# A change to a kernel

A Trainium2 kernel in raw Bass. Each change is traced through the code before it is run; then its result is given, and at the end why.

## The inputs

From the reference program:

~~~python
D_MODEL = 1024
BATCH = 1
SEQ = 256
DEPTH = 1
GDN_HEADS = 4
GDN_HEAD_DIM = 128
MLSTM_HEADS = 4
MLSTM_HEAD_DIM = 128
GDN_W = GDN_HEADS * GDN_HEAD_DIM
MLSTM_W = MLSTM_HEADS * MLSTM_HEAD_DIM
CONV_WIDTH = 4
GDN_CHUNK = 64
MLSTM_CHUNK = 64
PROJ_SIZES = (3 * GDN_W, GDN_W, GDN_HEADS, GDN_HEADS,
              2 * MLSTM_W, MLSTM_W, MLSTM_W, MLSTM_HEADS, MLSTM_HEADS)
PROJ_DIM = sum(PROJ_SIZES)
MEM_TOKENS = 256
XA_HEADS = 4
XA_HEAD_DIM = D_MODEL // XA_HEADS
PEER_HEADS = 8
PEER_N_KEYS = 128
PEER_N_EXPERTS = PEER_N_KEYS * PEER_N_KEYS
PEER_TOPK = 16
PEER_HALF = 128
PEER_QUERY_DIM = 2 * PEER_HALF
PEER_BLOCK = 128
NORM_EPS = 1e-6
DEPTH_2 = 2
N_A_LAYERS = DEPTH_2 // 2
N_B_LAYERS = DEPTH_2 - N_A_LAYERS
DN_ALPHA = (2.0 * DEPTH_2) ** 0.25
DN_BETA = (8.0 * DEPTH_2) ** -0.25
LN_EPS = 1e-5
FFN_DIM = int(math.ceil(8 * D_MODEL / 3 / 256)) * 256
SGU_HIDDEN = 4 * D_MODEL
SGU_HALF = SGU_HIDDEN // 2
SGU_GROUPS = 8
SGU_GROUP_DIM = SGU_HALF // SGU_GROUPS
def setup_inputs(seed=0):
    out = dict(first_inputs(seed))
    for name, value in second_inputs(seed + 1).items():
        if name != "x":
            out[name + "_2"] = value
    return out
def setup_inputs(seed=0):
    import zlib
    import numpy as np
    out = dict(_drawn_inputs(seed))
    spreads = {}
    factors = {'norm_mix_w': 5.847,
     'gdn_norm_w': 8.0,
     'mlstm_i_bias': 23.307,
     'mlstm_norm_w': 54.413,
     'norm_xa_w': 8.0,
     'norm_mem_w': 8.0,
     'norm_ffn_w': 64.0,
     'norm_final_w': 24.575,
     'rel_table_2': 3.962,
     'sgu_ln_g_2': 8.0,
     'sgu_ln_b_2': 51.489,
     'sgu_b_s_2': 4.709,
     'cmp_b1_2': 24.497}
    for name, (base, spread) in spreads.items():
        noise = np.random.default_rng([zlib.crc32(name.encode()), seed]).standard_normal(out[name].shape)
        drawn = base * np.exp(spread * noise) if base else spread * noise
        out[name] = jnp.asarray(drawn.astype(out[name].dtype))
    for name, factor in factors.items():
        out[name] = (out[name] * factor).astype(out[name].dtype)
    return out
~~~

## The kernel

This version passes the check below. Parts that the changes do not touch are left out, as marked.

~~~python
from contextlib import ExitStack, contextmanager
import numpy as np
import concourse.bass as bass
from concourse import mybir
F32 = mybir.dt.float32
U32 = mybir.dt.uint32
F32R = mybir.dt.float32r
ALU = mybir.AluOpType
ACT = mybir.ActivationFunctionType
AX_X = mybir.AxisListType.X
P = 128
D = 1024
SEQ = 256
TILES = SEQ // P
DC = D // P
COLS = 256
SLOT = DC * COLS
RING = 3
BUFFERS = 3
# ... lines 20 to 23 left out
HD = 128
CHUNK = 64
NCHUNK = SEQ // CHUNK
GW = HEADS * HD
# ... lines 28 to 30 left out
KEYS = 128
# ... lines 32 to 81 left out
class Signals:
    def __init__(self, nc, ctx, size):
        self.pools = [[ctx.enter_context(nc.semaphore(f"stage_{'even' if n == 0 else 'odd'}_{m}"))
                       for m in range(size)] for n in range(2)]
        self.stage = 0
        self.taken = 0
    def new(self):
        self.taken += 1
        return self.pools[self.stage % 2][self.taken - 1]
    def next_stage(self):
        self.stage += 1
        self.taken = 0
# ... lines 94 to 97 left out
class Weights:
    def __init__(self, ring, loaded, used):
        self.ring, self.loaded, self.used = ring, loaded, used
        self.segments = []
        self.count = 0
        self.issued = 0
        self.taken = 0
        self.hold = 1 << 30
# ... lines 106 to 113 left out
    def slot(self, g):
        return self.ring[:, g % RING, :]
# ... lines 116 to 128 left out
    def issue(self, sp, end):
        end = min(end, self.count)
        while self.issued < end:
            g = self.issued
            start, units, sources = [s for s in self.segments if s[0] <= g][-1]
            per = len(sources)
            body = RING // per
            u, k = divmod(g - start, per)
            last = min(start + units * per, end)
            turns = (last - g) // RING
            if k == 0 and per == RING and turns >= 3 and g >= RING:
                with sp.Fori(0, turns) as i:
                    for b in range(body):
                        for kk in range(per):
                            at = g + b * per + kk
                            self._one(sp, at, sources[kk], u + b + body * i, at // RING + i)
                self.issued += turns * RING
            else:
                self._one(sp, g, sources[k], u, g // RING)
                self.issued += 1
class Split:
    def __init__(self, k, ctx, name, shape):
        self.hi = k.sb(ctx, name + "_hi", shape, F32R)
        self.lo = k.sb(ctx, name + "_lo", shape, F32R)
    def at(self, *index):
        return self.hi[index], self.lo[index]
class Splitter:
    def __init__(self, k, ctx, g0, buffers=BUFFERS):
        self.k, self.g0, self.buffers = k, g0, buffers
        self.parts = k.split_parts
        if self.parts is None:
            self.parts = k.sb(ctx, "split_slots", [P, buffers, 2, SLOT], F32R)
        self.begun = 1 if k.begun == g0 else 0
        self.before = k.before
        self.high_done = k.sig.new()
        self.eaten = k.sig.new()
    def buffer(self, n):
        return (self.g0 + n) % self.buffers
    def high(self, act, n, i=0, per=0):
# ... lines 168 to 170 left out
        act.wait_ge(self.k.w.loaded[g % RING], 16 * (g // RING + per // RING * i + 1))
        if n >= self.buffers:
            act.wait_ge(self.eaten, n - self.buffers + 1 + per * i)
        elif self.before:
            act.wait_ge(*self.before.splits_eaten)
        for half in range(2):
            p = slice(half * SLOT // 2, (half + 1) * SLOT // 2)
            act.activation(self.parts[:, b, 0, p], self.k.w.slot(g)[:, p], ACT.Copy).then_inc(self.high_done, 1)
    def low(self, dve, n, i=0, per=0):
        if n < self.begun:
            return
        g, b = self.g0 + n, self.buffer(n)
        for half in range(2):
            p = slice(half * SLOT // 2, (half + 1) * SLOT // 2)
            dve.wait_ge(self.high_done, 2 * (n - self.begun) + half + 1 + 2 * per * i)
            ins = dve.tensor_tensor(self.parts[:, b, 1, p], self.k.w.slot(g)[:, p], self.parts[:, b, 0, p].bitcast(F32),
                                    ALU.subtract)
        ins.then_inc(self.k.w.used[g % RING], 1)
    def ready(self, pe, n, i=0, per=0):
        g = self.g0 + n
        pe.wait_ge(self.k.w.used[g % RING], g // RING + per // RING * i + 1)
    def panel(self, n):
        return [self.parts[:, self.buffer(n), q, :].rearrange("p (c n) -> p c n", c=DC) for q in range(2)]
    def rows(self, n):
        return [self.parts[:, self.buffer(n), q, :].rearrange("p (r n) -> p r n", r=2) for q in range(2)]
# ... lines 196 to 203 stand in the diff
    def highs(self, act):
        for half in range(2):
            self.high(act, half)
    def lows(self, dve):
        for half in range(2):
# ... lines 209 to 221 stand in the diff
    def __init__(self, splits_eaten, highed=None, written=None, banks_read=(), parts=None, turn=None):
        self.splits_eaten, self.highed, self.written, self.banks_read = splits_eaten, highed, written, banks_read
        self.parts, self.turn = parts, turn
        self.waited = 0
    def rows_high(self, pe):
        for signal, value in self.banks_read:
            pe.wait_ge(signal, value)
        if self.highed:
            pe.wait_ge(*self.highed)
    def rows_low(self, pe):
        if self.written:
            pe.wait_ge(*self.written)
    def part(self, pe, m, i):
        if m == 0 and i == 0:
            for signal, value in self.banks_read:
                pe.wait_ge(signal, value)
        value = self.parts(m, i)
        if value > self.waited:
            self.waited = value
            pe.wait_ge(self.written[0], value)
def high_first(pe, before, out, operands, x_on_right):
    started = []
    def banks():
# ... lines 245 to 288 left out
def passes(pe, out, left, right, start, stop):
    (lh, ll), (rh, rl) = left, right
    pe.matmul(out, lh, rh, start=start, stop=False)
    pe.matmul(out, lh, rl, start=False, stop=False)
    return pe.matmul(out, ll, rh, start=False, stop=stop)
def split_high(act, dst, src, scale=1.0):
    return act.activation(dst, src, ACT.Copy, scale=scale)
def split_low(dve, dst, src, hi, scale=1.0):
    return dve.scalar_tensor_tensor(dst, src, scale, hi.bitcast(F32), ALU.mult, ALU.subtract)
class Program:
    def __init__(self, nc, ctx, a):
        self.nc, self.ctx, self.a = nc, ctx, a
        self.names = {}
        self.split_parts = None
        self.begun = None
        self.open = None
        self.before = None
        self.gains_free = None
        self.sig = Signals(nc, ctx, 68)
        ring = self.sb(ctx, "ring", [P, RING, SLOT])
        loaded = [ctx.enter_context(nc.semaphore(f"slot_loaded_{r}")) for r in range(RING)]
        used = [ctx.enter_context(nc.semaphore(f"slot_used_{r}")) for r in range(RING)]
        self.w = Weights(ring, loaded, used)
        self.x = self.sb(ctx, "x_natural", [P, TILES, D])
        self.xT = Split(self, ctx, "x_transposed", [P, DC, SEQ])
        self.ident = self.sb(ctx, "ident", [P, P])
# ... lines 315 to 320 stand in the diff
        self.bias_spread = ctx.enter_context(nc.semaphore("bias_spread"))
        self.table_landed = ctx.enter_context(nc.semaphore("bias_table_landed"))
        self.masks_landed = ctx.enter_context(nc.semaphore("masks_landed"))
        self.boot = ctx.enter_context(nc.semaphore("booted"))
        self.psum = ctx.enter_context(nc.psum_tensor("banks", [P, 8, 512], F32))
    def sb(self, ctx, name, shape, dt=F32):
        self.names[name] = self.names.get(name, 0) + 1
        if self.names[name] > 1:
            name = f"{name}_{self.names[name]}"
        return ctx.enter_context(self.nc.sbuf_tensor(name, shape, dt))
    @contextmanager
    def lasting_splits(self):
        with ExitStack() as ctx:
            self.split_parts = self.sb(ctx, "split_slots", [P, BUFFERS, 2, SLOT], F32R)
            yield
            self.split_parts = None
    @contextmanager
    def joined_stages(self):
        self.sig.next_stage()
        with self.nc.Block() as block:
            self.open, self.before = block, None
            @block.gpsimd
# ... lines 343 to 354 left out
    def stream(self, sp):
        self.w.issue(sp, min(self.w.taken + RING, self.w.hold))
# ... lines 357 to 362 left out
def use_slot(pe, k, g, turn=None):
    pe.wait_ge(k.w.loaded[g % RING], 16 * ((g // RING if turn is None else turn) + 1))
def used_slot(engine, k, g, turn=None):
    engine.wait_ge(k.w.used[g % RING], (g // RING if turn is None else turn) + 1)
def linker(engine, step):
    count = [0]
    def link(ins):
        count[0] += 1
        ins.then_inc(step, 1)
        engine.wait_ge(step, count[0])
    return link
# ... lines 374 to 377 left out
class Begun:
    def __init__(self, k):
        self.x_landed = [k.sig.new() for _ in range(TILES)]
        self.ident_landed, self.gain_landed, self.cols_landed, self.ones_landed, self.zeroed = (k.sig.new() for _ in range(5))
        self.high, self.written = (k.sig.new() for _ in range(2))
def begin_program(k, begun, gain, bias, padded):
# ... lines 384 to 386 left out
    def _(sp):
        for i in range(TILES):
            sp.dma_start(k.x[:, i, :], a["x"][0][i * P:(i + 1) * P, :]).then_inc(begun.x_landed[i], 16)
        sp.dma_start(gain, a["norm_mix_w"].partition_broadcast(P).rearrange("p a d -> p (a d)")).then_inc(begun.gain_landed, 16)
        k.w.issue(sp, RING)
        sp.dma_start(k.cols[:, :], a["parameter_columns"]).then_inc(begun.cols_landed, 16)
        sp.dma_start(k.ones[:, :], consts[:, C_ONES, :]).then_inc(begun.ones_landed, 16)
    @block.scalar
    def _(act):
        act.dma_start(k.ident[:, :], consts[:, C_IDENT, :]).then_inc(begun.ident_landed, 16)
    @block.vector
    def _(dve):
        dve.memset(k.eps[:, 0:1], EPS).then_inc(k.boot, 1)
        dve.memset(k.eps[:, 1:2], LN_EPS).then_inc(k.boot, 1)
        dve.memset(padded[:, :, 0:3], 0.0).then_inc(begun.zeroed, 1)
        dve.memset(bias.table[32:33, :], NEG).then_inc(begun.zeroed, 1)
COL_MIX, COL_XA, COL_MEM, COL_FFN, COL_CONV, COL_B1 = 0, 8, 16, 24, 32, 112
def turn_chunks(pe, k, src, tile, ready, first=0, normed=None, own=range(8)):
    for c in own:
        if normed is not None and c % 4 == 0:
            pe.wait_ge(normed, 2 * tile + c // 4 + 1)
        ins = pe.transpose(k.psum[:, first + 2 * tile + c // 4, c % 4 * P:(c % 4 + 1) * P], src[:, c * P:(c + 1) * P],
# ... lines 409 to 417 stand in the diff
    warm = k.sb(ctx, "unused_root", [P, 1])
    squared, rooted, recip, normed, banks = (k.sig.new() for _ in range(5))
    highs, lows = split_turned(k, 4, k.xT, banks, begun.high, begun.written)
    begin = Beginning(k)
    @block.scalar
    def _(act):
        act.wait_ge(k.boot, 2)
        act.activation(warm[:, :], k.eps[:, 0:1], ACT.Sqrt)
        for i in range(TILES):
            act.wait_ge(begun.x_landed[i], 16)
            act.activation(xn[:, i, :], k.x[:, i, :], ACT.Square, accum_out=stat[:, 0, i:i + 1]).then_inc(squared, 1)
            act.wait_ge(squared, i + 1)
            act.activation(stat[:, 1, i:i + 1], stat[:, 0, i:i + 1], ACT.Sqrt, bias=k.eps[:, 0:1], scale=1.0 / D
                           ).then_inc(rooted, 1)
        highs(act, 0, 2)
        begin.highs(act)
        highs(act, 2, 4)
    @block.vector
    def _(dve):
        for i in range(TILES):
            dve.wait_ge(rooted, i + 1)
            dve.reciprocal(stat[:, 2, i:i + 1], stat[:, 1, i:i + 1]).then_inc(recip, 1)
            if i == 0:
                dve.wait_ge(begun.gain_landed, 16)
            dve.wait_ge(recip, i + 1)
            for n in range(2):
                own = slice(n * D // 2, (n + 1) * D // 2)
                dve.scalar_tensor_tensor(xn[:, i, own], k.x[:, i, own], stat[:, 2, i:i + 1], gain[:, own],
                                         ALU.mult, ALU.mult).then_inc(normed, 1)
# ... lines 447 to 458 left out
def split_turned(k, first, dst, banks, high, written):
    def highs(act, at=0, end=4):
        for b in range(at, end):
            act.wait_ge(banks, b + 1)
            split_high(act, dst.hi[bank_part(b)], bank4(k, first + b)).then_inc(high, 1)
    def lows(dve, at=0, end=4):
        for b in range(at, end):
            dve.wait_ge(high, b + 1)
            split_low(dve, dst.lo[bank_part(b)], bank4(k, first + b), dst.hi[bank_part(b)]).then_inc(written, 1)
    return highs, lows
def split_banks(k, first, dst, banks, high, written):
    def highs(act):
        for b in range(4):
            act.wait_ge(banks, b + 1)
            split_high(act, dst.hi[:, 2 * b:2 * b + 2, :], bank2(k, first + b)).then_inc(high, 1)
    def lows(dve):
        for b in range(4):
            dve.wait_ge(high, b + 1)
            split_low(dve, dst.lo[:, 2 * b:2 * b + 2, :], bank2(k, first + b), dst.hi[:, 2 * b:2 * b + 2, :]
                      ).then_inc(written, 1)
# ... lines 479 to 481 left out
def panels(k, items, small=None, along=None):
# ... lines 483 to 485 left out
    with ExitStack() as ctx, k.stage() as block:
        split = Splitter(k, ctx, g0)
        act_read, dve_read, narrow_landed, narrow_high, narrow_low, narrow_done = (k.sig.new() for _ in range(6))
        read = ((act_read, len(by_act) + (1 if small else 0)), (dve_read, len(by_dve)))
# ... lines 490 to 534 left out
        def _(act):
# ... lines 536 to 545 left out
            for m in range(len(items)):
                if m + BUFFERS < len(items):
                    split.high(act, m + BUFFERS)
                if m in by_act:
                    func, scale = items[m][3], items[m][4]
# ... lines 551 to 622 left out
        own = slice(i * P, (i + 1) * P)
        for half in range(2):
# ... lines 625 to 632 left out
        added = k.sig.new()
# ... lines 634 to 661 left out
        sq = k.sb(ctx, "qk_squares", [P, 8, SEQ])
# ... lines 663 to 672 left out
        tapped, shaped, squared, sums, rooted, inverted, normed, scaled, gates_landed, expd, logs, cums, turned, copied, gstep = \
# ... lines 674 to 932 left out
        diag, low, up, rowexp, A, Y, W, X = (mats(n) for n in
            ("gc_diagonal", "decay_low", "decay_up", "row_exp", "A", "AtW", "inv_T", "inv"))
# ... lines 935 to 937 left out
        vs, ps, acts, pools, picked, multiplied, squared, Ys, updated = (k.sig.new() for _ in range(9))
# ... lines 939 to 1110 left out
        gain = k.sb(ctx, "head_gains", [P, HD + GW])
        vs, ps, acts, pools, landed, gained, panel_done, panel_read = (k.sig.new() for _ in range(8))
# ... lines 1113 to 1116 left out
        read, squares, gates = (s.go, s.mh), (diag, work), (s.z, s.mo)
# ... lines 1118 to 1122 left out
        def quad(bank, p=slice(0, P)):
            return k.psum[p, bank, :].rearrange("p (h d) -> p h d", h=HEADS)
        def two(bank, p=slice(0, P)):
# ... lines 1126 to 1234 left out
            def low(f):
                split.low(dve, f)
# ... lines 1237 to 1442 left out
def mixer_output(k, s, dst, gains):
    with ExitStack() as ctx, k.stage() as block:
        banks, high, written = (k.sig.new() for _ in range(3))
        gains_landed = k.sig.new()
        highs, lows = split_turned(k, 4, dst, banks, high, written)
        begin = Beginning(k)
# ... lines 1449 to 1470 left out
        k.before = Before((written, 4), (high, 4), (written, 4), parts=lambda m, i: 2 * i + m // 2 + 1)
    return gains_landed, 32
class PositionBias:
    def __init__(self, k, ctx):
        self.table = k.sb(ctx, "relative_table", [33, NH])
        self.onehot = k.sb(ctx, "bucket_onehot", [33, DISTS])
        self.rows = k.sb(ctx, "bias_by_distance", [NH, DISTS])
class MixerState:
    def __init__(self, k, ctx):
        def sb(name, shape):
            return k.sb(ctx, name, shape)
# ... lines 1482 to 1513 left out
def attend_memory(k, qT, kT, v):
    DH = D // HEADS
    scale = DH ** -0.5
    with ExitStack() as ctx, k.stage() as block:
# ... lines 1518 to 1520 left out
        scored, maxed, negated, expd, recip, scaled, turned, copied, mixed, high, written = (k.sig.new() for _ in range(11))
        highs, lows = split_banks(k, 4, k.xT, mixed, high, written)
        begin, before = Beginning(k), k.before
# ... lines 1524 to 1527 left out
        def _(pe):
# ... lines 1529 to 1543 left out
            for h in range(HEADS):
                pe.wait_ge(copied, h + 1)
                for half in range(2):
                    for m in range(2):
                        lo = h * DH + half * P
# ... lines 1549 to 1552 left out
        def _(dve):
# ... lines 1554 to 1558 left out
            for h in range(HEADS):
                dve.wait_ge(expd, 2 * (h + 1))
                dve.reciprocal(c[:, 3, 2 * h:2 * h + 2], c[:, 2, 2 * h:2 * h + 2]).then_inc(recip, 1)
                dve.wait_ge(recip, h + 1)
# ... lines 1563 to 1567 left out
        def _(act):
            act.wait_ge(*before.splits_eaten)
            begin.highs(act)
            for e in range(PAIRS):
                h, i = e // 2, e % 2
                act.wait_ge(negated, h + 1)
                act.activation(prob[:, e, :], k.psum[:, h, i * SEQ:(i + 1) * SEQ], ACT.Exp, bias=c[:, 1, e:e + 1],
                               scale=scale, accum_out=c[:, 2, e:e + 1]).then_inc(expd, 1)
            for h in range(HEADS):
                act.wait_ge(turned, h + 1)
                act.activation(probT[:, h, :, :], bank2(k, 4 + h), ACT.Copy).then_inc(copied, 1)
            highs(act)
        k.idle_pool(block)
        k.before = Before((written, 4), (high, 4), (written, 4), parts=lambda m, i: m + 1)
# ... lines 1582 to 1584 left out
def peer(k):
    with ExitStack() as ctx:
        room = ExpertRoom(k, ctx)
        k.split_parts = room.splits
        k.w.hold = k.w.taken + PEER_HEADS
        pick_and_run_experts(k, room)
        k.split_parts = None
    k.w.hold = 1 << 30
class ExpertRoom:
    def __init__(self, k, ctx):
        with ExitStack() as early:
# ... lines 1596 to 1601 stand in the diff
    def __init__(self, k, ctx):
        def sb(name, *shape, dt=F32):
            return k.sb(ctx, name, [P, *shape], dt)
        self.qT = sb("peer_q_T", HALVES, SEQ)
        self.keysT = sb("sub_keys_T", HALVES, KEYS)
        self.score = sb("key_scores", PEER_HEADS, 4, KEYS)
        self.rest = sb("scores_without_top", 4, KEYS)
        self.top = sb("top_scores", PEER_HEADS, 4, TOPK)
        self.topi = sb("top_keys_int", PEER_HEADS, 4, TOPK, dt=U32)
        self.topf = sb("top_keys", PEER_HEADS, 4, TOPK)
        self.cand = sb("candidates", TILES, TOPK, TOPK)
        self.crest = sb("candidates_without_top", TILES, TOPK * TOPK)
        self.best = sb("best", TILES, PEER_HEADS, TOPK)
        self.pos = sb("best_position", PEER_HEADS, TILES, TOPK, dt=U32)
        self.ab = sb("position_parts_int", TILES, 2, TOPK, dt=U32)
        self.abf = sb("position_parts", TILES, 2, TOPK)
        self.hit = [sb(f"position_hits_{b}", 4, TOPK, TOPK) for b in range(2)]
        self.picked = sb("picked_row_and_column", 4, PICKS)
        self.gate = sb("picked_gates", TILES, PICKS)
        self.col = sb("gate_sums", 2, TILES * PEER_HEADS)
class ExpertTiles:
    def __init__(self, k, ctx, g0):
        self.k, self.g0 = k, g0
        self.tables = [k.a["peer_u"], k.a["peer_v"][0].rearrange("(i j) d -> j i d", j=KEYS)]
        self.sixths = k.w.ring[:, :, :].rearrange("p r (f n) -> p (r f) n", f=2)
        self.hi = k.sb(ctx, "expert_hi", [P, 2, D], F32R)
        self.lo = k.sb(ctx, "expert_lo", [P, 2, D], F32R)
        self.high_done, self.low_done, self.eaten = (k.sig.new() for _ in range(3))
        self.first = 2 * ((g0 + PEER_HEADS) % RING)
# ... lines 1631 to 1634 left out
    def halves(self, n, half):
        own = slice(half * D // 2, (half + 1) * D // 2)
        return self.hi[:, n % 2, own], self.lo[:, n % 2, own]
# ... lines 1638 to 1645 left out
    def high(self, act, n, half):
        if half == 0:
            act.wait_ge(self.k.expert_landed[n % 6], 16 * (n // 6 + 1))
        if n >= 2:
            act.wait_ge(self.eaten, 2 * (n - 2) + half + 1)
        split_high(act, self.halves(n, half)[0], self.landing(n, half)).then_inc(self.high_done, 1)
    def low(self, dve, n, half):
        dve.wait_ge(self.high_done, 2 * n + half + 1)
        hi, lo = self.halves(n, half)
        split_low(dve, lo, self.landing(n, half), hi).then_inc(self.low_done, 1)
DEPTH = 47
FILL_FROM = 2
SLOT_LOWS = {(0, 1): 4, (1, 0): 5, (1, 7): 6, (1, 14): 7}
# ... lines 1659 to 1661 left out
LAST_SCATTER = KEYS - 4
# ... lines 1663 to 1667 left out
def pick_and_run_experts(k, room):
    g0 = k.w.take(PEER_HEADS)
    with ExitStack() as ctx, k.stage() as block:
        split = Splitter(k, ctx, g0)
        r = room.picks
        tiles = ExpertTiles(k, ctx, g0)
        acts = room.acts
        numbers = k.sb(ctx, "key_numbers", [P, KEYS])
        picksT = k.sb(ctx, "picks_T", [P, 3, SEQ])
        gelu = k.sb(ctx, "gelu", [P, 2, SEQ])
        with ExitStack() as early:
# ... lines 1679 to 1684 stand in the diff
        @block.sync
        def _(sp):
            sp.dma_start(numbers[:, :], k.a["constants"][:, C_IOTA * P:(C_IOTA + 1) * P]).then_inc(numbered, 16)
            sp.dma_start(r.keysT[:, :, :], k.a["peer_sub_keys"].rearrange("d (m n) -> d m n", n=KEYS)).then_inc(landed, 16)
# ... lines 1689 to 1694 stand in the diff
        def _(pe):
            def panel(m):
                if m >= 4:
                    pe.wait_ge(q_copied, m - 3)
                split.ready(pe, m)
                wh, wl = split.panel(m)
                for j in range(2):
                    own = slice(j * P, (j + 1) * P)
                    for c in range(DC):
                        ins = passes(pe, k.psum[:, m % 4, j * SEQ:(j + 1) * SEQ], (wh[:, c, own], wl[:, c, own]),
                                     k.xT.at(slice(0, P), c), c == 0, c == DC - 1)
                ins.then_inc(split.eaten, 1)
# ... lines 1707 to 1716 left out
            def u_products(m):
                if m >= 2:
                    pe.wait_ge(gelus, m - 1)
                for half in range(2):
                    pe.wait_ge(tiles.low_done, 2 * m + half + 1)
                    hi, lo = (part.rearrange("p (c n) -> p c n", c=DC // 2) for part in tiles.halves(m, half))
# ... lines 1723 to 1726 left out
                    ins.then_inc(tiles.eaten, 1)
            def turn_picks():
                pe.wait_ge(reduced, PEER_HEADS)
                for i in range(TILES):
                    for s in range(2):
                        at = (2 * s + i) * P
                        ins = pe.transpose(k.psum[:, 4, at:at + P], r.picked[:, 2 * i + s, :], k.ident[:, :])
                ins.then_inc(turned, 1)
                pe.wait_ge(vs, 5)
                for i in range(TILES):
                    ins = pe.transpose(k.psum[:, 5, i * P:(i + 1) * P], r.gate[:, i, :], k.ident[:, :])
                ins.then_inc(turned, 1)
            def scatter(g):
                pe.wait_ge(onehots, (GROUP + 1) * (g + 1))
                if g >= 4:
                    pe.wait_ge(multiplied, g - 3)
                for q in range(GROUP):
# ... lines 1744 to 1749 stand in the diff
                    pe.wait_ge(multiplied, GROUPS)
# ... lines 1751 to 1761 stand in the diff
            pe.wait_ge(landed, 16)
            for h in range(PEER_HEADS):
                scores(h)
                if h + 2 < PEER_HEADS:
                    panel(h + 2)
            for m in range(KEYS):
                u_products(m)
                if m == DEPTH + 1:
# ... lines 1770 to 1777 stand in the diff
                split.finished(act, m)
                act.activation(r.qT[:, 2 * m:2 * m + 2, :], bank2(k, m % 4), ACT.Copy).then_inc(q_copied, 1)
            def scores(h):
                act.wait_ge(scored, h + 1)
                act.activation(r.score[:, h, :, :], k.psum[:, 4 + h % 2, :].rearrange("p (a n) -> p a n", a=4),
                               ACT.Copy).then_inc(score_copied, 1)
            def activate(m):
                act.wait_ge(tiles.eaten, 2 * m + 2)
# ... lines 1786 to 1790 left out
                if seen < SEQ:
                    ins = act.activation(acts[:, m, seen:], product(m)[:, seen:], ACT.Gelu)
                ins.then_inc(gelus, 1)
            def place(g, done):
                act.wait_ge(made, g + 1)
                src = k.psum[:, g % 4, :].rearrange("p (q m) -> p m q", q=GROUP)
                act.activation(acts[:, done:, GROUP * g:GROUP * (g + 1)], src[:, done:, :], ACT.Copy).then_inc(placed, 1)
            def weights_high(m):
                if m >= 4:
                    act.wait_ge(tiles.eaten, 2 * KEYS + 2 * (m - 4) + 2)
                split_high(act, weighted[:, m % 4, 0, :], acts[:, m, :]).then_inc(w_high, 1)
# ... lines 1802 to 1813 left out
            for m in range(KEYS):
                tiles.high(act, m + 2, 0)
                activate(m)
                tiles.high(act, m + 2, 1)
                if m == DEPTH - 2:
                    act.wait_ge(vs, 2)
                    act.activation(r.gate[:, :, :].rearrange("p i n -> p (i n)"),
                                   r.best[:, :, :, :].rearrange("p i h n -> p (i h n)"), ACT.Exp).then_inc(expd, 1)
                if m == DEPTH + 1:
                    act.wait_ge(turned, 1)
                    act.activation(picksT[:, 0:2, :], bank2(k, 4), ACT.Copy).then_inc(copied, 1)
# ... lines 1825 to 1827 left out
            act.wait_ge(gated, KEYS - 1 - FIRST_SCATTER)
            for m in range(2):
                weights_high(m)
            for m in range(KEYS):
                if m + 2 < KEYS:
# ... lines 1833 to 1838 stand in the diff
            for h in range(PEER_HEADS):
                pool.wait_ge(hits, h + 1)
                part = r.hit[h % 2][:, :, :, :]
                pool.tensor_tensor(part, part, r.topf[:, h, :, :].unsqueeze(2).broadcast_to([P, 4, TOPK, TOPK]),
                                   ALU.mult).then_inc(chosen, 1)
        @block.vector
        def _(dve):
            done = [0]
            lows = [0]
            def fill(upto):
                if lows[0] < upto:
                    tiles.low(dve, lows[0] // 2, lows[0] % 2)
                    lows[0] += 1
# ... lines 1852 to 1926 left out
            for h in range(PEER_HEADS):
                most = 0 if h < FILL_FROM else 4 + per_head * (h - FILL_FROM)
                pauses = [0]
                def between():
                    slot = SLOT_LOWS.get((h, pauses[0]))
# ... lines 1932 to 1959 left out
            for m in range(FIRST_SCATTER, KEYS):
# ... lines 1961 to 1968 left out
                    multiply(g, m + 1)
            for m in range(2):
                weights_low(m)
            for m in range(KEYS):
                if m + 2 < KEYS:
# ... lines 1974 to 2022 stand in the diff
    sp.dma_start(gains[:, 1, :], k.a["ln_b_2"][layer, n].partition_broadcast(P)).then_inc(landed, 16)
class PostNorm:
    def __init__(self, k, ctx, split, gains, which, slots, final=False, squares=None, last=False):
        self.last = last
        self.k, self.split, self.gains, self.which, self.slots = k, split, gains, which, slots
        self.sq = k.sb(ctx, "centred_squares", [P, TILES, D]) if squares is None else squares
        self.stat = k.sb(ctx, "norm_stats", [P, 6, TILES])
        (self.gains_landed, self.tile_done, self.summed, self.negated, self.squared, self.rooted, self.recip, self.gained,
         self.normed, self.banks, self.highed, self.written) = (k.sig.new() for _ in range(12))
        self.begin = None if final else Beginning(k)
        self.gains_free = k.gains_free
        self.free = slots - BUFFERS
        self.halves = [slice(n * D // 2, (n + 1) * D // 2) for n in range(2)]
# ... lines 2036 to 2039 left out
    def store(self, sp):
        k = self.k
        sp.wait_ge(self.gains_landed, 32)
        if not self.begin:
            for i in range(TILES):
                sp.wait_ge(self.normed, 2 * i + 2)
                sp.dma_start(k.a["out"][0][i * P:(i + 1) * P, :], k.x[:, i, :]).then_inc(k.stored, 16)
            sp.wait_ge(k.stored, 16 * TILES)
    def low(self, dve, b):
        dst = self.k.xT
        dve.wait_ge(self.highed, b + 1)
        split_low(dve, dst.lo[bank_part(b)], bank4(self.k, 4 + b), dst.hi[bank_part(b)]).then_inc(self.written, 1)
    def high(self, act, b):
        act.wait_ge(self.banks, b + 1)
        split_high(act, self.k.xT.hi[bank_part(b)], bank4(self.k, 4 + b)).then_inc(self.highed, 1)
    def vector(self, dve):
        k, gains, stat = self.k, self.gains, self.stat
# ... lines 2057 to 2059 left out
        for i in range(TILES):
            x = k.x[:, i, :]
            dve.wait_ge(self.tile_done, i + 1)
            dve.scalar_tensor_tensor(x, x, DN_ALPHA, accumulated(k, i), ALU.mult, ALU.add,
                                     accum_out=stat[:, 0, i:i + 1]).then_inc(self.summed, 1)
# ... lines 2065 to 2079 left out
    def scalar(self, act):
        k, stat = self.k, self.stat
# ... lines 2082 to 2085 left out
        for i in range(TILES):
# ... lines 2087 to 2090 left out
            act.activation(self.sq[:, i, :], k.x[:, i, :], ACT.Square, bias=stat[:, 1, i:i + 1],
                           accum_out=stat[:, 2, i:i + 1]).then_inc(self.squared, 1)
            act.wait_ge(self.squared, i + 1)
            act.activation(stat[:, 3, i:i + 1], stat[:, 2, i:i + 1], ACT.Sqrt, bias=k.eps[:, 1:2],
                           scale=1.0 / D).then_inc(self.rooted, 1)
# ... lines 2096 to 2098 left out
    def ends(self):
        self.k.before = Before((self.tile_done, TILES), (self.highed, 4), (self.written, 4), ((self.written, 1),),
                               turn=self.turn_last)
        self.k.gains_free = self.normed
    def turn_last(self, pe, chunks):
        turn_chunks(pe, self.k, self.k.x[:, 1, :], 1, self.banks, 4, self.normed, chunks)
# ... lines 2105 to 2116 left out
    own = slice(i * P, (i + 1) * P)
    for half in range(2):
        cols = slice(half * 512, (half + 1) * 512)
        ins = passes(pe, k.psum[:, 2 * i + half, :], (aT[0][:, own], aT[1][:, own]), (w[0][:, cols], w[1][:, cols]),
                     start, stop)
# ... lines 2122 to 2165 left out
class RmsNorm:
    def __init__(self, k, ctx, split, gain, gain_landed, slots, begin):
        self.k, self.split, self.gain, self.gain_landed = k, split, gain, gain_landed
        self.xn = k.sb(ctx, "normed_rows", [P, TILES, D])
        self.stat = k.sb(ctx, "row_stats", [P, 3, TILES])
        self.warm = k.sb(ctx, "unused_root", [P, 1])
        (self.tile_done, self.added, self.squared, self.rooted, self.recip, self.normed, self.banks, self.highed,
         self.written) = (k.sig.new() for _ in range(9))
        self.begin = Beginning(k) if begin else None
        self.free = slots - BUFFERS
    def low(self, dve, b):
        dst = self.k.xT
        dve.wait_ge(self.highed, b + 1)
        split_low(dve, dst.lo[bank_part(b)], bank4(self.k, 4 + b), dst.hi[bank_part(b)]).then_inc(self.written, 1)
# ... lines 2180 to 2182 left out
    def vector(self, dve):
        k, stat = self.k, self.stat
# ... lines 2185 to 2187 left out
        def scale(i):
# ... lines 2189 to 2205 left out
    def scalar(self, act):
        k, stat = self.k, self.stat
        def squares(i):
# ... lines 2209 to 2222 left out
    def turn_last(self, pe, chunks):
        turn_chunks(pe, self.k, self.xn[:, 1, :], 1, self.banks, 4, self.normed, chunks)
# ... lines 2225 to 2233 left out
    def ends(self):
        self.k.before = Before((self.tile_done, TILES), (self.highed, 4), (self.written, 4), ((self.written, 1),),
                               turn=self.turn_last)
# ... lines 2237 to 2288 left out
        silus, gated, highs, lows = (k.sig.new() for _ in range(4))
# ... lines 2290 to 2395 left out
            def low(u, i):
                dve.wait_ge(highs, u + 1 + TURN * i)
                split_low(dve, hidden.lo[:, u % 2, :, :], act_out[:, u % 2, :, :], hidden.hi[:, u % 2, :, :]).then_inc(lows, 1)
# ... lines 2399 to 2415 left out
GATED = SGU_HALF // COLS
# ... lines 2417 to 2431 left out
        parts = k.sb(ctx, "sgu_part_stats", [P, TILES, GATED, 6])
        stat = k.sb(ctx, "sgu_stats", [P, TILES, 4])
# ... lines 2434 to 2620 left out
    def __init__(self, k, ctx):
        self.k_sel = k.sb(ctx, "k_sel_T", [P, KVG, SEQ])
        self.k_win = k.sb(ctx, "k_win_T", [P, KVG, SEQ])
        self.v_sel = k.sb(ctx, "v_sel", [P, TILES, KVG * HDIM])
        self.v_win = k.sb(ctx, "v_win", [P, TILES, KVG * HDIM])
        self.k_cmp = k.sb(ctx, "k_cmp_T", [P, KVG, 16])
        self.v_cmp = k.sb(ctx, "v_cmp", [16, KVG, HDIM])
        self.bias = k.sb(ctx, "position_bias", [P, NH, BIAS_W])
class CompressEnd:
    def __init__(self, k, ctx, s):
        self.k, self.s = k, s
        self.sums = k.sb(ctx, "cmp_hidden_sums", [KVG * NCMP, 2, COLS])
        self.hid = k.sb(ctx, "cmp_hidden", [P, 2, 2, KVG * NCMP])
        self.w2 = k.sb(ctx, "cmp_w2", [P, 2, 2, HDIM])
        self.half = [slice(0, HDIM), slice(HDIM, P)]
# ... lines 2636 to 2685 left out
        landed, panel_read, paired, blocked, summed, copied = (k.sig.new() for _ in range(6))
        half = [slice(0, HDIM), slice(HDIM, P)]
# ... lines 2688 to 2772 left out
        k.before = Before((split.eaten, SLOTS_KV), banks_read=((panel_read, SLOTS_KV), (summed, 2), (copied, 16)))
# ... lines 2774 to 2779 left out
def query_and_attend(k, s, qT, gates):
# ... lines 2781 to 2783 left out
    with ExitStack() as ctx, k.stage() as block:
# ... lines 2785 to 2800 left out
        landed, scored, biased, negmax, expd, vs, weighed, turned, copied, outs, high, written = \
            (k.sig.new() for _ in range(12))
        begin = Beginning(k)
# ... lines 2804 to 2812 left out
        def queries(pe, m, halves=range(2)):
# ... lines 2814 to 2853 left out
        def turn(pe, h):
# ... lines 2855 to 3008 left out
        def _(act):
            def exps(q):
                b = q % 3
                for i, scored_of, done in ((1, second, 1), (0, first, 2)):
                    act.wait_ge(negmax, 3 * q + done)
                    for hh in range(2):
                        for branch in range(2):
                            act.activation(scored_of[b][:, hh, branch, :], scored_of[b][:, hh, branch, :], ACT.Exp,
                                           bias=c[b][:, 0, hh, i, branch + 1:branch + 2],
                                           accum_out=c[b][:, 1, hh, i, branch + 1:branch + 2])
                act.wait_ge(negmax, 3 * q + 3)
                for hh in range(2):
                    for i in range(TILES):
                        ins = act.activation(cs[b][:, hh, i, 0:NCMP], cs[b][:, hh, i, 0:NCMP], ACT.Exp,
                                             bias=c[b][:, 0, hh, i, 0:1])
                ins.then_inc(expd, 1)
            def copy(h):
# ... lines 3026 to 3032 left out
                act.activation(cT[b][0:NCMP, :], k.psum[0:NCMP, 5, B:2 * B], ACT.Copy).then_inc(copied, 1)
            def output(j):
                act.wait_ge(outs, j + 1)
                split_high(act, k.xT.hi[:, j, :], k.psum[:, 6 + j % 2, 0:SEQ]).then_inc(high, 1)
            def queries_out(m):
                split.finished(act, m)
                act.activation(qT[:, 2 * m:2 * m + 2, :], bank2(k, 7), ACT.Copy, scale=HDIM ** -0.5).then_inc(odd_read, 1)
# ... lines 3040 to 3043 left out
            split_high(act, narrows.hi[:, :, :], narrow[:, :, :]).then_inc(narrow_high, 1)
# ... lines 3045 to 3047 left out
            for n in range(NH // 2 + 3):
# ... lines 3049 to 3053 left out
                if n == 0:
                    queries_out(1)
                    act.wait_ge(gates_turned, 1)
                    act.activation(gates[:, :, :], k.psum[:, 5, SEQ:SEQ + TILES * WIDTH].rearrange("p (i n) -> p i n", i=TILES),
                                   ACT.Copy).then_inc(narrow_read, 1)
                if n == 3:
                    queries_out(3)
                if n == NH // 2:
                    begin.highs(act)
                if n >= 3:
                    output(n - 3)
        k.idle_pool(block)
        k.before = Before((written, NH // 2), (high, NH // 2), (written, NH // 2), ((copied, 3 * NH),),
# ... lines 3067 to 3074 stand in the diff
            spatial_gating(k, gains)
        s = SharedKV(k, ctx)
        with ExitStack() as inner, k.joined_stages():
            end = CompressEnd(k, inner, s)
            swiglu(k, gains, 2)
            shared_kv(k, s, end)
# ... lines 3081 to 3130 left out
def mixer_and_memory(k):
    with ExitStack() as ctx:
        s = MixerState(k, ctx)
        with ExitStack() as core:
            bias = PositionBias(k, core)
            memT = Split(k, core, "memory_T", [P, DC, SEQ])
            with ExitStack() as inner:
# ... lines 3138 to 3140 left out
                gain, xn = rows[:, 0:D], rows[:, D:3 * D].rearrange("p (i d) -> p i d", i=TILES)
# ... lines 3142 to 3150 left out
        with ExitStack() as inner:
# ... lines 3152 to 3154 left out
            with k.joined_stages():
                landed = mixer_output(k, s, k.xT, gains)
# ... lines 3157 to 3198 left out
~~~

## The check

Each version is built for the chip and then run in the instruction-level simulator with its race detector on. The run must end, and the outputs must be finite and agree with the reference within bounds. A version can fail by a data race, a semaphore race, a deadlock, NaN or inf, wrong values, a read of memory that it has not written, or a refusal by the build. The simulator fills memory that was never written with NaN and refuses most reads of bytes that still belong to an earlier tile.

## Change 1, to the kernel above

~~~diff
--- before.py
+++ after.py
@@ -196,8 +196,8 @@
     def finished(self, engine, n, i=0, per=0):
         engine.wait_ge(self.eaten, n + 1 + per * i)
 class Beginning:
-    def __init__(self, k):
-        self.k, self.g = k, k.w.taken
+    def __init__(self, k, parts=None):
+        self.k, self.g, self.parts = k, k.w.taken, parts
         self.b = self.g % BUFFERS
         k.begun = self.g
         self.high_done = k.sig.new()
@@ -209,13 +209,15 @@
             self.low(dve, half)
     def high(self, act, half):
         k, p = self.k, slice(half * SLOT // 2, (half + 1) * SLOT // 2)
+        parts = k.split_parts if self.parts is None else self.parts
         act.wait_ge(k.w.loaded[self.g % RING], 16 * (self.g // RING + 1))
-        act.activation(k.split_parts[:, self.b, 0, p], k.w.slot(self.g)[:, p], ACT.Copy).then_inc(self.high_done, 1)
+        act.activation(parts[:, self.b, 0, p], k.w.slot(self.g)[:, p], ACT.Copy).then_inc(self.high_done, 1)
     def low(self, dve, half):
         k, p = self.k, slice(half * SLOT // 2, (half + 1) * SLOT // 2)
+        parts = k.split_parts if self.parts is None else self.parts
         dve.wait_ge(self.high_done, half + 1)
-        ins = dve.tensor_tensor(k.split_parts[:, self.b, 1, p], k.w.slot(self.g)[:, p],
-                                k.split_parts[:, self.b, 0, p].bitcast(F32), ALU.subtract)
+        ins = dve.tensor_tensor(parts[:, self.b, 1, p], k.w.slot(self.g)[:, p], parts[:, self.b, 0, p].bitcast(F32),
+                                ALU.subtract)
         if half == 1:
             ins.then_inc(k.w.used[self.g % RING], 1)
 class Before:
@@ -315,6 +317,7 @@
         self.ones = self.sb(ctx, "ones", [P, P])
         self.cols = self.sb(ctx, "parameter_columns", [P, NCOLS])
         self.eps = self.sb(ctx, "epsilons", [P, 2])
+        self.final_stat = self.sb(ctx, "final_stats", [P, 4, TILES])
         self.stored = ctx.enter_context(nc.semaphore("output_stored"))
         self.expert_landed = [ctx.enter_context(nc.semaphore(f"expert_rows_landed_{n}")) for n in range(6)]
         self.bias_stored = ctx.enter_context(nc.semaphore("bias_rows_stored"))
@@ -409,9 +412,9 @@
                            k.ident[:, :])
         if c % 4 == 3:
             ins.then_inc(ready, 1)
-def stand_in(pe, k, n):
+def stand_in(pe, k, n, bank=1):
     for _ in range(n):
-        pe.matmul(k.psum[:, 1, 0:P], k.ident[:, :], k.ones[:, :], start=True, stop=True)
+        pe.matmul(k.psum[:, bank, 0:P], k.ident[:, :], k.ones[:, :], start=True, stop=True)
 def first_norm(k, ctx, begun, xn, gain):
     block = k.open
     stat = k.sb(ctx, "row_stats", [P, 3, TILES])
@@ -1596,6 +1599,10 @@
             self.splits = k.sb(early, "split_slots", [P, BUFFERS, 2, SLOT], F32R)
             k.sb(early, "first_blocks", [P, PICKS_AT * SEQ - 2 * BUFFERS * SLOT])
             self.picks = PickRoom(k, early)
+        with ExitStack() as late:
+            self.next_splits = k.sb(late, "split_slots", [P, BUFFERS, 2, SLOT], F32R)
+            k.sb(late, "norm_gain_bias", [P, 2, D])
+            self.final_gain = k.sb(late, "final_gain", [P, D])
         self.acts = k.sb(ctx, "expert_weights", [P, KEYS, SEQ])
 PICKS_AT = 60
 class PickRoom:
@@ -1679,6 +1686,8 @@
             rows, cols = (k.sb(early, name, [P, 2, GROUP, P]) for name in ("row_onehot", "column_onehot"))
         weighted = k.sb(ctx, "weighted_split", [P, 4, 2, SEQ], F32R)
         assert PICKS_AT > FIRST_SCATTER + 2
+        begin = Beginning(k, room.next_splits)
+        gain_landed, squared = (k.sig.new() for _ in range(2))
         (landed, numbered, q_copied, scored, score_copied, found, hits, chosen, reduced, vs, expd, turned, copied,
          gelus, gated, onehots, made, placed, multiplied, w_high, w_low, v_done, added) = (k.sig.new() for _ in range(23))
         STEPS = 35
@@ -1689,6 +1698,13 @@
             k.stream(sp)
             for n in range(2 * KEYS):
                 tiles.load(sp, n)
+            sp.wait_ge(w_low, KEYS)
+            sp.dma_start(room.final_gain[:, :], k.a["norm_final_w"].partition_broadcast(P)).then_inc(gain_landed, 16)
+            sp.wait_ge(tiles.low_done, 2 * (2 * KEYS - 2))
+            k.w.issue(sp, begin.g + 1)
+            sp.wait_ge(tiles.low_done, 2 * 2 * KEYS)
+            k.w.issue(sp, begin.g + RING)
+            sp.wait_ge(gain_landed, 16)
         def product(m):
             return k.psum[:, 6 + m % 2, 0:SEQ]
         @block.tensor
@@ -1744,6 +1760,11 @@
                     ins = pe.matmul(k.psum[:, g % 4, q * P:(q + 1) * P], rows[:, g % 2, q, :], cols[:, g % 2, q, :],
                                     start=True, stop=True)
                 ins.then_inc(made, 1)
+            def v_tile(m, half, i):
+                hi, lo = tiles.halves(KEYS + m, half)
+                own = slice(i * P, (i + 1) * P)
+                return passes(pe, k.psum[:, 2 * i + half, :], (weighted[:, m % 4, 0, own], weighted[:, m % 4, 1, own]),
+                              (hi, lo), m == 0, m == KEYS - 1)
             def v_products(m):
                 n = KEYS + m
                 if m == 0:
@@ -1751,11 +1772,8 @@
                 pe.wait_ge(w_low, m + 1)
                 for half in range(2):
                     pe.wait_ge(tiles.low_done, 2 * n + half + 1)
-                    hi, lo = tiles.halves(n, half)
                     for i in range(TILES):
-                        own = slice(i * P, (i + 1) * P)
-                        ins = passes(pe, k.psum[:, 2 * i + half, :], (weighted[:, m % 4, 0, own], weighted[:, m % 4, 1, own]),
-                                     (hi, lo), m == 0, m == KEYS - 1)
+                        ins = v_tile(m, half, i)
                     ins.then_inc(tiles.eaten, 1)
             panel(0)
             panel(1)
@@ -1770,8 +1788,16 @@
                     turn_picks()
                 for g in scattered_after(m):
                     scatter(g)
-            for m in range(KEYS):
+            for m in range(KEYS - 2):
                 v_products(m)
+            for i in range(TILES):
+                for m in (KEYS - 2, KEYS - 1):
+                    pe.wait_ge(w_low, m + 1)
+                    for half in range(2):
+                        pe.wait_ge(tiles.low_done, 2 * (KEYS + m) + half + 1)
+                        ins = v_tile(m, half, i)
+                ins.then_inc(v_done, 1)
+            stand_in(pe, k, 10, 7)
         @block.scalar
         def _(act):
             def queries(m):
@@ -1833,6 +1859,15 @@
                     weights_high(m + 2)
                     for half in range(2):
                         tiles.high(act, KEYS + m + 2, half)
+                if m == KEYS // 2:
+                    act.activation(k.final_stat[:, 3, 0:1], k.eps[:, 0:1], ACT.Sqrt)
+            act.wait_ge(w_low, KEYS)
+            begin.highs(act)
+            act.wait_ge(added, 1)
+            act.activation(acts[:, 0:D // SEQ, :].rearrange("p m n -> p (m n)"), k.x[:, 0, :], ACT.Square,
+                           accum_out=k.final_stat[:, 0, 0:1]).then_inc(squared, 1)
+            act.wait_ge(squared, 1)
+            act.activation(k.final_stat[:, 1, 0:1], k.final_stat[:, 0, 0:1], ACT.Sqrt, bias=k.eps[:, 0:1], scale=1.0 / D)
         @block.gpsimd
         def _(pool):
             k.sig.clear_other(pool)
@@ -1974,49 +2009,50 @@
                     weights_low(m + 2)
                     for half in range(2):
                         tiles.low(dve, KEYS + m + 2, half)
-            dve.wait_ge(tiles.eaten, 4 * KEYS)
             for t in range(TILES):
+                begin.low(dve, t)
+                dve.wait_ge(v_done, t + 1)
                 dve.tensor_tensor(k.x[:, t, :], accumulated(k, t), k.x[:, t, :], ALU.add).then_inc(added, 1)
 def final_norm(k):
     with ExitStack() as ctx, k.stage() as block:
         gain = k.sb(ctx, "final_gain", [P, D])
-        sq = k.sb(ctx, "final_squares", [P, TILES, D])
-        stat = k.sb(ctx, "final_stats", [P, 3, TILES])
+        sq = k.sb(ctx, "final_squares", [P, D])
+        stat = k.final_stat
         banks, high, written, normed = (k.sig.new() for _ in range(4))
         highs, lows = split_turned(k, 4, k.xT, banks, high, written)
-        begin = Beginning(k)
-        landed, squares, rooted, vs = (k.sig.new() for _ in range(4))
+        squared, rooted, recip = (k.sig.new() for _ in range(3))
         @block.sync
         def _(sp):
-            sp.dma_start(gain[:, :], k.a["norm_final_w"].partition_broadcast(P)).then_inc(landed, 16)
             k.stream(sp)
+        def turn_last(pe, chunks):
+            turn_chunks(pe, k, k.x[:, 1, :], 1, banks, 4, normed, chunks)
         @block.tensor
         def _(pe):
-            for i in range(TILES):
-                turn_chunks(pe, k, k.x[:, i, :], i, banks, 4, normed)
+            stand_in(pe, k, 6)
+            turn_chunks(pe, k, k.x[:, 0, :], 0, banks, 4, normed)
+            stand_in(pe, k, 4)
+            pe.wait_ge(rooted, 1)
+            stand_in(pe, k, 4)
         @block.scalar
         def _(act):
-            for i in range(TILES):
-                act.activation(sq[:, i, :], k.x[:, i, :], ACT.Square, accum_out=stat[:, 0, i:i + 1]).then_inc(squares, 1)
-            act.wait_ge(squares, TILES)
-            act.activation(stat[:, 1, :], stat[:, 0, :], ACT.Sqrt, bias=k.eps[:, 0:1], scale=1.0 / D).then_inc(rooted, 1)
-            begin.highs(act)
+            act.activation(sq[:, :], k.x[:, 1, :], ACT.Square, accum_out=stat[:, 0, 1:2]).then_inc(squared, 1)
+            act.wait_ge(squared, 1)
+            act.activation(stat[:, 1, 1:2], stat[:, 0, 1:2], ACT.Sqrt, bias=k.eps[:, 0:1], scale=1.0 / D).then_inc(rooted, 1)
             highs(act)
         @block.vector
         def _(dve):
-            link = linker(dve, vs)
-            dve.wait_ge(rooted, 1)
-            link(dve.reciprocal(stat[:, 2, :], stat[:, 1, :]))
-            dve.wait_ge(landed, 16)
             for i in range(TILES):
+                if i == 1:
+                    dve.wait_ge(rooted, 1)
+                dve.reciprocal(stat[:, 2, i:i + 1], stat[:, 1, i:i + 1]).then_inc(recip, 1)
+                dve.wait_ge(recip, i + 1)
                 for n in range(2):
                     part = k.x[:, i, n * D // 2:(n + 1) * D // 2]
                     dve.scalar_tensor_tensor(part, part, stat[:, 2, i:i + 1], gain[:, n * D // 2:(n + 1) * D // 2],
                                              ALU.mult, ALU.mult).then_inc(normed, 1)
-            begin.lows(dve)
             lows(dve)
         k.idle_pool(block)
-        k.before = Before((written, 4), (high, 4), (written, 4), ((written, 1),))
+        k.before = Before((high, 4), (high, 4), (written, 4), turn=turn_last)
 def load_gains(k, sp, gains, landed, which):
     layer, n = divmod(which, 3)
     sp.dma_start(gains[:, 0, :], k.a["ln_g_2"][layer, n].partition_broadcast(P)).then_inc(landed, 16)
@@ -3067,8 +3103,8 @@
                           parts=lambda m, i: 2 * m + 2)
 def second_block(k):
     with ExitStack() as ctx:
+        ctx.enter_context(k.lasting_splits())
         gains = k.sb(ctx, "norm_gain_bias", [P, 2, D])
-        ctx.enter_context(k.lasting_splits())
         with k.joined_stages():
             final_norm(k)
             swiglu(k, gains, 0)
~~~

### Trace

1. Hunks in order.
 - `Beginning` takes `parts` and writes it instead of `k.split_parts`.
 - `final_stat` [P,4,2] becomes permanent (32 bytes a partition).
 - `stand_in` takes a bank.
 - `ExpertRoom` lays out `next_splits`, a gain/bias placeholder and `final_gain`, frees them, and `acts` takes the same bytes.
 - The expert stage gains `begin`, `gain_landed` and `squared`; sync gains the gain DMA and ring issues.
 - PE: `v_tile`, the last two expert pairs run tile by tile, `v_done`, ten stand-ins in bank 7.
 - ACT: a Sqrt warm-up, `begin.highs`, the square and root of tile 0.
 - DVE: `begin.low` and `v_done` replace the wait `tiles.eaten, 4 * KEYS`.
 - `final_norm`: gain DMA and `Beginning` removed, tile 1's transposes moved to `turn_last`, `k.before` rewritten.
 - `second_block`: `lasting_splits` is entered before `gains`.

2. Do the aliased addresses agree? `next_splits` takes 3·2·2048·4 = 49152 bytes, the placeholder 8192 and `final_gain` 4096, ending at 61440. `second_block` now allocates splits, gains, then `final_norm`'s `gain` in that order. `acts` is 128·256·4 = 131072 bytes and covers the range. The common base depends on callers left out; the layout itself matches.

3. Is `acts` dead when overwritten? The gain DMA follows `sp.wait_ge(w_low, KEYS)` and ACT waits `act.wait_ge(w_low, KEYS)` before `begin.highs`. The 128th weight low subtracts from `acts` after its high, so both readers are finished. `sp.wait_ge(gain_landed, 16)` precedes the stage's end, which covers the landing wait removed from `final_norm`.

4. Can the square of tile 0 hit the begun panel? It writes `acts[:, 0:4, :]`, bytes 0 to 4095, which is inside split buffer 0. The input sizes give 16 projection slots, 4 mixer output, 16 memory attention and 8 query slots: 44. Then `begin.b` = 44 % 3 = 2, bytes 32768 to 49151. The takes themselves are partly left out, but on this count the regions are disjoint.

5. Ring reuse. `first` = 2·(44 % 3) = 4. If tiles follow the sixths cyclically, tiles 252 and 253 sit in sixths 4 and 5, 254 and 255 in 0 and 1, 250 and 251 in 2 and 3. Slot 2 is loaded after `low_done` 508, which covers tiles 0 to 253; the other slots after 512. `k.stream` stopped at `hold` = 44, so issuing to 45 and then 47 continues exactly. `loaded[2]` reaches 16·15 = 240, the value `begin.high` awaits.

6. Expert products. Pairs 0 to 125 raise `eaten` to 256 + 252 = 508. The largest tile wait is 2·253 + 2 = 508 and the largest `weights_high` wait is 256 + 246 + 2 = 504. No printed wait needs the missing four increments. Tiles 254 and 255 occupy opposite buffers, so both stay live through the two passes. `v_done` 1 follows the last write of banks 0 and 1; DVE reads those while PE writes 2 and 3. The Trainium skill says matmuls complete in program order, so one increment on the last is enough.

7. Bank 7 stand-ins: the last reader of bank 7 is the activation for product 127, whose result must pass through the weight splits before `w_low` 128. That chain closes it. The DVE tail waits for `begin` halves that ACT produces without needing DVE's additions, so no cycle appears.

8. `final_norm` arithmetic. Tile 0's root was made before the stage boundary. Tile 1's in-place scaling waits `rooted`, which follows `squared`, so the square has read it. Each reciprocal is followed by `recip, i + 1`. `used[2]` was raised by `begin.low`, and `begun` equals 44 for the next splitter. These reads have writers and waits.

9. Transposes: tile 0 fills banks 4 and 5, tile 1 fills 6 and 7 in `turn_last`. For each bank, ACT's `highs` copies it and raises `high`; then DVE's `lows` waits `high, b + 1`, reads the same PSUM bank again through `split_low`, and raises `written`. So `high` = 4 says nothing about DVE's reads. DVE starts `lows` only after all four `normed` increments.

10. What protects those DVE reads from the next stage's PE writes? The old tuple ended `((written, 1),)`, its `banks_read`, which PE is to wait for before hi-operand products. The new tuple is `Before((high, 4), (high, 4), (written, 4), turn=turn_last)`, so `banks_read` is empty. `PostNorm.ends` and `RmsNorm.ends`, which also use a turn, keep the `written, 1` wait.

11. Does `swiglu` write banks 4 to 7 first? The output products use `k.psum[:, 2 * i + half, :]`, banks 0 to 3. If those sums persist through its unit loop, gate and up products need banks 4 to 7, and unit 0 would follow the repeated pattern. Those lines and most of `high_first` are left out, so the bank is inferred. `(written, 1)` fits a first product in bank 4, whose low is b = 0.

12. On that inference: ACT finishes bank 4's high, PE turns tile 1 and starts hi products in bank 4, and DVE may still be reading bank 4 for b = 0. `rows_low`'s `written, 4` gates lo-operand products, which come after the hi ones. The Trainium skill says a TensorE write and a VectorE read of one bank and quadrant collide, and that the hardware does not arbitrate. No printed line restores the order.

13. Other risks: `highs` on ACT now needs `turn_last` called from the next stage. `high_first` presumably makes that call, but its body is left out, so a hang is possible and less likely. `gain` and `sq` may be overlaid by `swiglu`; complete products follow `normed` 4 and ACT's square, so that use closes.

14. Weighing: the expert-stage aliasing, ring reloads and counts hold on the inferred slot count. The strongest fault is the lost `written, 1` wait, leaving DVE's low read of bank 4 unordered with PE's next product. The forecast is a PSUM data race, tempered by the unseen first bank and `high_first` body.

Verdict before the run: it fails with a data race (chance of passing: 35 in 100).

### Result

The version read memory that it had not written, or went out of bounds.

~~~text
RuntimeError: Attempt to read data for sbuf tensor final_gain_2 (id: 126) accessed memory that's potentially conflicting with
  - final_gain (line 333, 
~~~

## Trying a fix

The message is about `final_gain_2`: a read through it meets bytes that belong to `final_gain`; the rest is cut. `k.sb` numbers repeated names, so `ExpertRoom` makes `final_gain` and `final_norm` makes `final_gain_2`. The gain DMA writes through the first; the scaling reads through the second. Agreement of addresses, step 2, does not transfer ownership of the bytes. Moving that DMA into the expert stage set the fault off. The same slip awaits the begun panel: `begin` writes `next_splits`, while `second_block` reads a new `split_slots`. The repair must read through the writing handles and still reserve their space, as `room.splits` is used after `early` closes. Separately, step 12's unordered DVE read of bank 4 is closed by restoring `(written, 1)`.

~~~diff
--- before.py
+++ after.py
@@ -1601,7 +1601,7 @@
             self.picks = PickRoom(k, early)
         with ExitStack() as late:
-            self.next_splits = k.sb(late, "split_slots", [P, BUFFERS, 2, SLOT], F32R)
+            self.next_splits = k.next_splits = k.sb(late, "split_slots", [P, BUFFERS, 2, SLOT], F32R)
             k.sb(late, "norm_gain_bias", [P, 2, D])
-            self.final_gain = k.sb(late, "final_gain", [P, D])
+            self.final_gain = k.final_gain = k.sb(late, "final_gain", [P, D])
         self.acts = k.sb(ctx, "expert_weights", [P, KEYS, SEQ])
 PICKS_AT = 60
@@ -2016,5 +2016,6 @@
 def final_norm(k):
     with ExitStack() as ctx, k.stage() as block:
-        gain = k.sb(ctx, "final_gain", [P, D])
+        k.sb(ctx, "final_gain", [P, D])
+        gain = k.final_gain
         sq = k.sb(ctx, "final_squares", [P, D])
         stat = k.final_stat
@@ -2053,5 +2054,5 @@
             lows(dve)
         k.idle_pool(block)
-        k.before = Before((high, 4), (high, 4), (written, 4), turn=turn_last)
+        k.before = Before((high, 4), (high, 4), (written, 4), ((written, 1),), turn=turn_last)
 def load_gains(k, sp, gains, landed, which):
     layer, n = divmod(which, 3)
@@ -3105,4 +3106,5 @@
     with ExitStack() as ctx:
         ctx.enter_context(k.lasting_splits())
+        k.split_parts = k.next_splits
         gains = k.sb(ctx, "norm_gain_bias", [P, 2, D])
         with k.joined_stages():
~~~

The gain and the begun panel are now written and read through one handle each, while the new allocations only hold the space, so totals stay equal. The restored wait needs DVE's first low, which depends on tile 0's transposes and ACT's first high, not on `turn_last`, so it adds no cycle. Risks are a base address that differs in left-out callers, the unseen body of `high_first`, and a ring or race fault that the early stop hid. A pass is more likely than not. Chance of passing: 76 in 100.

The patched version passed the check.

The run confirms that reading through the writing handles clears the refusal. If the two bases agree, which rests on lines left out, the addresses read stay as they were, so for the reported fault the patch only quiets the check. The patched version was not run on a chip. Nothing of the change's prefetch is given up. That the wait `(written, 1)` closes a race rests on step 11's guess at left-out lines. No run tested that wait or the `next_splits` hunk alone, so neither is proven necessary.

## Why change 1 failed

The rule comes from the check's description: most reads of bytes that still belong to an earlier tile are refused. In the kernel before the change, `final_norm` loaded its own `gain` through the same handle that it read.

The offsets agree, and `gain_landed` orders the DMA. The common base lies in lines not printed. If it is the same for both allocations, a chip would read the intended gain, and only the checker objects to this read.

The trace in hindsight. Step 2 asked "Do the aliased addresses agree?" and stopped at matching offsets. Step 8 then said "These reads have writers and waits" without asking under which name. Following the name counter in the printed `sb` for each allocation that shares bytes would have shown it.

Step 14's claim that the expert-stage aliasing holds is false for the same reason, and the forecast named a data race where the run reported a refused read.

The slot, ring and semaphore counts of steps 4 to 6 recount correctly, the slots from the input sizes: 44 slots, `loaded` 240, `low_done` 508, `eaten` 508.

Steps 10 to 12 named the missing `((written, 1),)`. The patched version restores it. Whether its absence alone races was not run. The hang floated in step 13 did not occur: the patched version keeps `turn=turn_last` and its run ends.

To carry over. When data is prefetched into bytes that a later allocation is meant to inherit, check that the reader uses the handle that wrote them, for each buffer handed over, as well as the same address. This checker tracks ownership by tensor, so matching offsets are not enough.
